# A change to a kernel

A Trainium2 kernel in Tile. Each change is traced through the code before it is run; then its result is given, and at the end why.

## The inputs

From the reference program:

~~~python
D_MODEL = 2048
BATCH = 1
SEQ = 256
DEPTH = 1
N_META = 16
POOL_WIDTH = D_MODEL // 2
POOL_WINDOWS = (2, 4, 8, 16)
N_POOL_GROUPS = len(POOL_WINDOWS)
POOL_GROUP_DIM = POOL_WIDTH // N_POOL_GROUPS
CONV_WIDTH = D_MODEL // 2
CONV_KERNEL = 31
D_FF = 4 * D_MODEL
IN_COLS = POOL_WIDTH + 2 * CONV_WIDTH + 2 * D_MODEL
RMS_EPS = 1e-6
LN_EPS = 1e-5
kernel_name = "hybrid_pool_conformer_gated_block"
_drawn_inputs = setup_inputs
def setup_inputs(seed: int = 0) -> dict:
    key = jax.random.key(seed)
    ks = jax.random.split(key, 24)
    f32 = jnp.float32
    n = lambda k, shape, s: jax.random.normal(k, shape, f32) * s
    gain = lambda k, shape: 1.0 + 0.05 * jax.random.normal(k, shape, f32)
    return {
        "x": jax.random.normal(ks[0], (BATCH, SEQ, D_MODEL), f32),
        "meta": n(ks[1], (N_META, D_MODEL), 1.0),
        "g_pre_mix": gain(ks[2], (DEPTH, D_MODEL)),
        "w_in": n(ks[3], (DEPTH, D_MODEL, IN_COLS), D_MODEL ** -0.5),
        "w_pool_grp": n(ks[4], (DEPTH, N_POOL_GROUPS, POOL_GROUP_DIM, POOL_GROUP_DIM), POOL_GROUP_DIM ** -0.5),
        "pool_scale": gain(ks[5], (DEPTH, POOL_WIDTH)),
        "w_pool_out": n(ks[6], (DEPTH, POOL_WIDTH, D_MODEL), POOL_WIDTH ** -0.5),
        "w_dw": n(ks[7], (DEPTH, CONV_KERNEL, CONV_WIDTH), CONV_KERNEL ** -0.5),
        "b_dw": n(ks[8], (DEPTH, CONV_WIDTH), 0.02),
        "conv_ln_g": gain(ks[9], (DEPTH, CONV_WIDTH)),
        "conv_ln_b": n(ks[10], (DEPTH, CONV_WIDTH), 0.02),
        "w_conv_out": n(ks[11], (DEPTH, CONV_WIDTH, D_MODEL), CONV_WIDTH ** -0.5),
        "w_o": n(ks[12], (DEPTH, D_MODEL, D_MODEL), D_MODEL ** -0.5),
        "g_post_mix": gain(ks[13], (DEPTH, D_MODEL)),
        "g_pre_mlp": gain(ks[14], (DEPTH, D_MODEL)),
        "w_up": n(ks[15], (DEPTH, D_MODEL, D_FF), D_MODEL ** -0.5),
        "w_down": n(ks[16], (DEPTH, D_FF, D_MODEL), D_FF ** -0.5),
        "g_post_mlp": gain(ks[17], (DEPTH, D_MODEL)),
    }
def setup_inputs(seed=0):
    import zlib
    import numpy as np
    out = dict(_drawn_inputs(seed))
    spreads = {}
    factors = {'b_dw': 3.682, 'conv_ln_b': 6.905}
    for name, (base, spread) in spreads.items():
        noise = np.random.default_rng([zlib.crc32(name.encode()), seed]).standard_normal(out[name].shape)
        drawn = base * np.exp(spread * noise) if base else spread * noise
        out[name] = __import__('jax').numpy.asarray(drawn.astype(out[name].dtype))
    for name, factor in factors.items():
        out[name] = (out[name] * factor).astype(out[name].dtype)
    return out
~~~

## The kernel

This version passes the check below. Parts that the changes do not touch are left out, as marked.

~~~python
from contextlib import ExitStack
import concourse.bass as bass
import concourse.tile as tile
from concourse import mybir
from concourse.masks import make_identity
from concourse._compat import with_exitstack
F32 = mybir.dt.float32
F32R = mybir.dt.float32r
I32 = mybir.dt.int32
AF = mybir.ActivationFunctionType
ALU = mybir.AluOpType
PSUM = bass.MemoryType.PSUM
P = 128
CK = 4
CW = 512
RMS_EPS = 1e-6
LN_EPS = 1e-5
class Plan:
# ... lines 19 to 25 left out
    def add(self, engine, cost, f, reads=(), writes=(), late=0.0):
        i = len(self.work)
        before = set()
        for b in reads:
            if b in self.writer:
                before.add(self.writer[b])
        for b in writes:
            before.update(self.readers.get(b, ()))
            if b in self.writer:
                before.add(self.writer[b])
        for b in reads:
            self.readers.setdefault(b, []).append(i)
        for b in writes:
            self.writer[b] = i
            self.readers[b] = []
        before.discard(i)
        self.work.append((engine, cost, f, sorted(before), late))
    def order(self):
        n = len(self.work)
        after = [[] for _ in range(n)]
        for i, (_, _, _, before, _) in enumerate(self.work):
# ... lines 47 to 49 left out
        for i, (engine, cost, _, _, _) in enumerate(self.work):
# ... lines 51 to 53 left out
        for i in reversed(range(n)):
            _, cost, _, _, late = self.work[i]
# ... lines 56 to 66 left out
        for _ in range(n):
# ... lines 68 to 76 left out
            e, cost, _, _, late = self.work[best]
# ... lines 78 to 96 left out
def hybrid_block(ctx: ExitStack, tc: tile.TileContext, ins: dict, out: bass.AP):
# ... lines 98 to 100 left out
    T, D = x.shape
    M = meta.shape[0]
    L = M + T
    NT = T // P
# ... lines 105 to 108 left out
    NG, GD, _ = w_grp.shape
# ... lines 110 to 119 left out
    FF = w_up.shape[1]
    PAD = TAPS - 1 - M
    assert PAD >= 0 and KP == KC == 8
    const = ctx.enter_context(tc.tile_pool(name="const", bufs=1))
    big = ctx.enter_context(tc.tile_pool(name="big", bufs=1))
    raws = ctx.enter_context(tc.tile_pool(name="raws", bufs=3))
    parts = ctx.enter_context(tc.tile_pool(name="parts", bufs=1))
    tmp = ctx.enter_context(tc.tile_pool(name="tmp", bufs=2))
# ... lines 128 to 134 left out
    def misc_tile(name):
        return psB.tile([P, CW], F32, tag="misc", name=name)
# ... lines 137 to 186 left out
    PF = 2 * CW
    NP = FF // PF
# ... lines 189 to 192 left out
    at = {"n": 0, "parts": 0}
# ... lines 194 to 200 left out
    def part_tile(tag, n, standing=False):
        key = f"{tag}{n % 3}"
        room = ready.pop(key) if key in ready else part_room(key, f"{tag}_{n}")
# ... lines 204 to 206 left out
    def open_chunk(loads=None):
        n = at["n"]
        at["n"] += 1
        src, (rows, width) = stream[n]
        raw = raws.tile([P, CK * CW], F32, tag="raw", name=f"raw_{n}")
        hi, lo = (part_tile(tag, at["parts"], n in standing_chunks) for tag in ("hi", "lo"))
        at["parts"] += 1
        flat, (raw, hi, lo) = raw, (t.rearrange("p (k c) -> p k c", k=rows) for t in (raw, hi, lo))
# ... lines 215 to 252 left out
    rb = const.tile([P, L], F32, name="rb")
# ... lines 254 to 313 left out
    for sign, base in ((1, 0), (-1, KD - 1)):
# ... lines 315 to 320 left out
        for _ in range(n):
# ... lines 322 to 357 left out
        src = x_in[:, t, sl]
        nc.scalar.activation(src, src, AF.Square, accum_out=ssq[:, t, b:b + 1])
# ... lines 360 to 366 left out
    def scale_roots():
# ... lines 368 to 374 left out
        sc["diag"] = [tmp.tile([P, L], F32R, tag="v", bufs=5, name=f"diag_{p}")
# ... lines 376 to 378 left out
        for t, at_, n in places:
            nc.vector.tensor_scalar_mul(hi[:, at_:at_ + n], ident[:, :n], r[:, t:t + 1])
        for t, at_, n in places:
# ... lines 382 to 384 left out
    def sum_rows(dst, parts):
        for n, part in enumerate(parts):
            nc.tensor.matmul(dst, ones, part, start=n == 0, stop=n == len(parts) - 1)
# ... lines 388 to 396 left out
    def mm2_high(acc, hi, act, k, cs, start, ts=slice(0, T), stop=False):
# ... lines 398 to 401 left out
    def mm2_low(acc, lo, act, k, cs, stop=False):
# ... lines 403 to 406 left out
        mm2_high(acc, hi, act, k, cs, first, stop=last)
        mm2_low(acc, lo, act, k, cs, stop=last)
# ... lines 409 to 430 left out
    def split(dst, k, src):
# ... lines 432 to 523 left out
    for _ in range(3):
# ... lines 525 to 551 left out
    GK = GD // P
# ... lines 553 to 568 left out
    def pool_items(g):
        w = 1 << g
        src = level(g - 1)[:, GK:, :] if g else z
        dst = level(g)
# ... lines 573 to 575 left out
        def add(q):
            at_ = first_col(g + q // GK) + lo_
            def f():
                nc.vector.tensor_add(dst[:, q:q + GK, at_:], src[:, q:q + GK, at_:],
                                     src[:, q:q + GK, at_ - w:L - w])
            return f
# ... lines 582 to 608 left out
        parts = []
# ... lines 610 to 668 left out
    after = []
# ... lines 670 to 742 left out
        dst = m[:, n * CK:(n + 1) * CK, :, t * P:(t + 1) * P]
# ... lines 744 to 775 left out
    later = {}
    class Norm:
# ... lines 778 to 785 left out
        def steps(self, t, last=None):
# ... lines 787 to 803 left out
    def square_of(src, norm, t, n, scale=1.0):
        junk = tmp.tile([P, CW], F32, tag="junk", bufs=1, name=f"sq_{norm}_{n}_{t}")
        nc.scalar.activation(junk, src, AF.Square, scale=scale, accum_out=norm[:, t, n:n + 1])
# ... lines 807 to 814 left out
    plan = Plan()
# ... lines 816 to 820 left out
    FORM_OF = {"3": SA4, "5": SA1, "6": SA2, "7": SA3}
    COLS_OF = {"P": 0, "R": 2}
    INTO = {"4": (1, 0), "2": (0, 0), "3": (0, 1), "5": (1, 1)}
    GIVES_O = {"1": [(0, 0, 1)], "6": [(0, 1, -1)], "7": [(1, 0, 1), (1, 1, -1)],
               "5": [(0, 1, 1)]}
    STEPS = "P2 X02 P1 P5 P3 P6 X03 R1 P7 X22 P4 X12 R3 R5 X13 R6 H R2 R7 X23 R4 X32 X33"
# ... lines 827 to 829 left out
    room_of[2] = raws.tile([P, CK * CW], F32, tag="raw", name="raw_o2")
# ... lines 831 to 836 left out
    steps = STEPS.split()
# ... lines 838 to 863 left out
    def loads_o():
        while wanted and free_rooms:
# ... lines 866 to 874 left out
            room = room_at[key] = free_rooms.pop(0)
# ... lines 876 to 881 left out
        src = source_o((0, COLS_OF[g] + 1))
# ... lines 883 to 890 left out
    def split_room(i, room, rows=CK, up=False):
        box, n, q = boxes.setdefault(i, {}), first_p + i, (first_p + i) % 3
        raw = room_of[room][:, :CK * CW]
# ... lines 894 to 903 left out
    def place_h1():
        later["h1"] = big.tile([P, NT, D], F32, tag="k8", bufs=2, name="h1")
# ... lines 906 to 908 left out
        plan.add("DVE", 2.22, lambda: nc.vector.tensor_add(a_, a_, b_),
                 reads=(f"raw{to}", f"raw{room}"), writes=(f"raw{to}",))
    def weights_o(i):
        s = steps[i]
        room = room_at[raw_key(s)]
# ... lines 914 to 930 left out
    def forms_o(f):
        dst, src, name = Sf[:, f[0], f[1]], A[:, f[0], f[1]], f"S{f[0]}{f[1]}"
        plan.add("ACT", 0.53, lambda: nc.scalar.copy(dst[:, :, 0, :], src), reads=("A",),
                 writes=(name,))
        plan.add("DVE", 0.62, lambda: nc.vector.tensor_sub(dst[:, :, 1, :], src,
                                                           f32(dst[:, :, 0, :])),
                 reads=("A", name), writes=(name,))
    def multiply(acc, box, form, start, stop, ks=range(CK)):
        for k in ks:
            for n, (a_, w_) in enumerate(((0, "hi"), (0, "lo"), (1, "hi"))):
# ... lines 941 to 944 left out
    begun = set()
    given = [0]
    gives = []
    def product_o(i):
        s = steps[i]
        q = (first_p + i) % 3
        parts_ = [f"hi{q}", f"lo{q}"]
        def add(bank, form, names, start, stop):
            begun.add(bank)
            plan.add("PE", 2.72, lambda: multiply(banks_o[bank], boxes[i], form, start, stop),
                     reads=parts_ + names, writes=(bank,))
        if s[0] == "X":
            n, kb = int(s[1]), int(s[2])
            for t in range(1 if i >= len(steps) - 2 else NT):
                bank = f"c{t}{n}"
                add(bank, m_block(t, kb), [f"m{kb}{t}"], bank not in begun, kb == 3)
            return
        g, n = s
        bank = "ab"["PR".index(g)] if n in "167" else "c%d%d" % (INTO[n][0], COLS_OF[g] + INTO[n][1])
        if n in A_OF:
            form, names = m_block(*A_OF[n]), []
        else:
            at_ = FORM_OF[n]
            form, names = (lambda k, a_: Sf[:, at_[0], at_[1], k, a_, :]), [f"S{at_[0]}{at_[1]}"]
        add(bank, form, names, n == "1" or bank not in begun, True)
        if n in GIVES_O:
# ... lines 971 to 973 left out
            assert all(j != j_ for j_, _, _ in gives)
            plan.add("ACT", 0.5, lambda: nc.scalar.copy(st, banks_o[bank]), reads=(bank,),
                     writes=(f"st{j}",))
        for t, c, sign in GIVES_O.get(n, ()):
            def f(name=f"c{t}{COLS_OF[g] + c}", add_=(nc.vector.tensor_add if sign > 0 else
                                                      nc.vector.tensor_sub)):
                add_(banks_o[name], banks_o[name], st)
            gives.append((j, f"c{t}{COLS_OF[g] + c}", lambda f=f, j=j, name=f"c{t}{COLS_OF[g] + c}":
                          plan.add("DVE", 0.62, f, reads=(f"st{j}",), writes=(name,))))
    def new_banks(make, *names):
        for name in names:
            def f(name=name):
                banks_o[name] = make(f"o_{name}")
            plan.add("PE", 0.0, f, writes=(name,) + (("mt0", "mt1") if make is misc_tile else ()))
    def m_last(t):
        f_pe, f_hi, f_lo = feature_steps(NB - 1, t, mt_of(NB - 1, t))
        plan.add("PE", 0.45, f_pe, writes=(f"mt{t}",))
        plan.add("ACT", 0.53, f_hi, reads=(f"mt{t}",), writes=(f"m3{t}",))
        plan.add("DVE", 0.62, f_lo, reads=(f"mt{t}", f"m3{t}"), writes=(f"m3{t}",))
    def load_g_mix():
        later["g_mix"] = g = big.tile([P, D], F32, tag="a", name="g_mix")
        nc.gpsimd.dma_start(g, ins["g_post_mix"].broadcast_to([P, D]))
    def evac_o(n, t, bank):
        plan.add("ACT", 0.65, lambda: square_of(banks_o[bank], norm1.ssq, t, n), reads=(bank,),
                 writes=("junk", f"ssq{t}"))
        plan.add("DVE", 0.62, lambda: last_factor(og[:, t, block(n)], banks_o[bank], n),
                 reads=(bank, "g_mix"), writes=(f"og{t}{n}",))
    new_banks(acc_tile, *(f"c{t}{n}" for n in range(NB - 1) for t in range(NT)))
    plan.add("DVE", 2.2, lambda: None, writes=[f"S{t}{h}" for t in range(2) for h in range(2)]
# ... lines 1003 to 1010 left out
    for i, s in enumerate(steps):
        for n in ((COLS_OF[s[0]], COLS_OF[s[0]] + 1) if s[0] in COLS_OF else (int(s[1]),)):
            last_step[n] = i
    for i, s in enumerate(steps):
        for w in range(max(i, 2), min(i + 3, len(steps))):
            if w not in boxes:
                weights_o(w)
        if s == "P1":
            new_banks(misc_tile, "a", "b")
        if s in ("R3", "R5", "X32", "X33") and "c03" not in made:
            made.append("c03")
            for t in range(NT):
                plan.add("PE", 0.0, lambda t=t: banks_o.update({f"c{t}3": acc_tile(f"o_c{t}3")}),
                         writes=(f"c{t}3", f"c{t}0"))
        product_o(i)
        for entry in list(gives):
            if entry[1] in begun:
                gives.remove(entry)
# ... lines 1029 to 1036 left out
        if i == max(last_step[n] for n in range(NB - 1)):
            for t in range(NT):
                plan.add("DVE", 0.4, lambda t=t: norm1.start(t), reads=(f"ssq{t}",),
                         writes=(f"v{t}",))
    assert not gives
    split_room(len(steps), room_at["U", 0], CK, True)
    at["parts"] = first_p + len(steps) + 1
    at["n"] += 3
    early = {}
    def split_early(n, tag, gone):
        raw = room_of[room_at["U", n]][:, :CK * CW]
        def high():
            early[n] = both = big.tile([P, 2, CK * CW], F32R, tag=tag, name=f"parts_up{n}")
            nc.scalar.copy(both[:, 0, :], raw)
        def low():
            nc.vector.tensor_sub(early[n][:, 1, :], raw, f32(early[n][:, 0, :]))
        name = f"raw{room_at['U', n]}"
# ... lines 1054 to 1056 left out
        plan.add("DVE", 2.22, low, reads=(name, f"early{n}"), writes=(f"early{n}",))
# ... lines 1058 to 1060 left out
    h1 = later["h1"]
    last_o = [banks_o["c03"], banks_o["c13"]]
    two = [boxes[len(steps) - 2], boxes[len(steps) - 1]]
    ups = [(boxes[len(steps)]["hi"], boxes[len(steps)]["lo"])]
# ... lines 1065 to 1067 left out
    def u2_tiles(t0, n, k0, nk):
        pt = misc_tile(f"ht_{t0}_{k0}").rearrange("p (k c) -> p k c", k=nk)
# ... lines 1070 to 1096 left out
    multiply(last_o[1], two[0], m_block(1, 2), False, False)
    multiply(last_o[1], two[1], m_block(1, 3), False, False, (0, 1))
    both(u2_tiles(0, 1, 0, CK))
    multiply(last_o[1], two[1], m_block(1, 3), False, True, (2, 3))
    square_of(last_o[1], norm1.ssq, 1, NB - 1)
    high, low = u2_tiles(0, 1, CK, CK)
    chain = norm1.steps(1)
# ... lines 1104 to 1106 left out
    for i, f in enumerate(chain[1:]):
# ... lines 1108 to 1113 left out
    def up_high(kc, t):
        for k in range(CK):
            for j, acc in enumerate(accs):
# ... lines 1117 to 1119 left out
    def up_low(kc):
        for k in range(CK):
            for j, acc in enumerate(accs):
# ... lines 1123 to 1152 left out
    A1, A2, S3, S1 = range(4)
    S2, S4 = 2, 3
    KH = PF // (2 * P)
    forms = []
    for b in range(2):
# ... lines 1158 to 1164 stand in the diff
    S2Q = S3Q
    def q_room(f):
        if f == S4Q and "s4" not in later:
            later["s4"] = tmp.tile([P, CW], F32, tag="junk", bufs=1, name="s4_q")
        return (later["s4"] if f == S4Q else F_raw[:, f, :]).rearrange("p (k t) -> p k t", k=KH)
    room_of = {}
    for b, tag in enumerate("ac"):
        room_of[b] = big.tile([P, CK * CW], F32, tag=tag, name=f"raw_{tag}")
# ... lines 1173 to 1205 stand in the diff
    def source(what, i):
        if what[0] == "U":
            h, pr, c = int(what[1]), "ab".index(what[2]), int(what[3])
            return columns(w_up, c * HALF[0], HALF[0], i * PF + h * CW + pr * HALF_CW, HALF)[0]
# ... lines 1210 to 1233 stand in the diff
            last_use[r] = n
    free_rooms = list(room_of)
    room_at = {}
    def load(r):
        src, (rows, width) = source(*r)
        room = room_at[r] = free_rooms.pop(0)
        ahead = len(room_at) <= 2
        plan.add("SP", 0.0 if ahead else 3.1, lambda: nc.sync.dma_start(
            room_of[room].rearrange("p (k c) -> p k c", k=rows), src),
            writes=(f"raw{room}",), late=len(room_at) if ahead else 3.6)
    def loads():
        while to_load and free_rooms:
            load(to_load.pop(0))
    split_at = {}
    first_n = at["parts"] - len(opened)
    slots = [(first_n + m_) % 3 for m_ in range(len(opened))]
    for m_, (hi_, lo_, _, _) in enumerate(opened):
        split_at[m_] = {"hi": hi_, "lo": lo_}
    FOURTH = 3
    wide_from = 1 + products.index("P5")
# ... lines 1254 to 1267 stand in the diff
        if "pair" not in later:
            later["pair"] = big.tile([P, 2, CK * CW], F32R, tag="k8", bufs=2, name="fourth_pair")
        return later["pair"][:, HALVES.index(tag), :]
    def split_raw(m_, room, names):
        box = split_at[m_] = {}
        q = slots[m_]
        up = products[m_][0] == "U"
        rows = HALF[0] if up else CK
        raw = room_of[room].rearrange("p (k c) -> p k c", k=rows)
        def high():
            box["hi"] = part_of("hi", m_, up).rearrange("p (k c) -> p k c", k=rows)
            nc.scalar.copy(box["hi"], raw)
        def low():
            box["lo"] = part_of("lo", m_, up).rearrange("p (k c) -> p k c", k=rows)
            nc.vector.tensor_sub(box["lo"], raw, f32(box["hi"]))
        plan.add("ACT", 1.83, high, reads=names, writes=(f"hi{q}",))
        plan.add("DVE", 2.22, low, reads=names + [f"hi{q}"], writes=(f"lo{q}",))
# ... lines 1285 to 1291 stand in the diff
                plan.add("DVE", 2.22, lambda a_=room_of[rooms[0]][:, :CK * CW],
                         b_=room_of[rooms[1]][:, :CK * CW]: nc.vector.tensor_add(a_, a_, b_),
                         reads=names, writes=names[:1])
            elif what[:5] == "bring":
                src, (rows, _) = source(what[6:], raws_[0][1])
# ... lines 1297 to 1299 left out
            else:
                split_raw(at_, rooms[0], names)
            for r in raws_:
                if last_use[r] == done:
                    free_rooms.append(room_at[r])
            loads()
    last_use_order = list(uses)
# ... lines 1307 to 1309 left out
    box2 = {}
    def square_h1(t, n):
        return lambda: square_of(h1[:, t, block(n)], ssq2, t, n)
    def mean2():
        box2["v"] = v = tmp.tile([P, NT], F32, tag="tot", name="tot2")
        nc.vector.reduce_sum(v, ssq2, axis=mybir.AxisListType.X)
        nc.vector.tensor_scalar(v, v, 1.0 / D, RMS_EPS, op0=ALU.mult, op1=ALU.add)
    def root2():
        box2["q"] = tmp.tile([P, NT], F32, tag="rs", bufs=1, name="rs_q_2")
        nc.scalar.activation(box2["q"], box2["v"], AF.Sqrt)
    def diag2():
        rsqrt(r2, box2["q"], box2["v"])
        bits, p_bits = (x_.bitcast(I32) for x_ in (r2, p2))
        nc.vector.tensor_scalar(p_bits, bits, EXPONENT, None, op0=ALU.bitwise_and)
        box2["diag"] = tmp.tile([P, T], F32R, tag="junk", bufs=1, name="diag2")
        for t in range(NT):
            nc.vector.tensor_scalar_mul(box2["diag"][:, t * P:(t + 1) * P], ident, p2[:, t:t + 1])
    def eps_of_scaled():
        nc.vector.tensor_scalar(eps2.bitcast(I32), r2.bitcast(I32), MANTISSA, ONE,
                                op0=ALU.bitwise_and, op1=ALU.bitwise_or)
        for _ in range(2):
            nc.vector.tensor_mul(eps2, eps2, eps2)
# ... lines 1332 to 1338 stand in the diff
            both_, f32(both_), rb[:, None, :T].broadcast_to([P, 2 * CK, T])),
            reads=("rb",), writes=(f"u2{g // 2}",))
    def up_pair(h, pr, i, accs, acc_names, s_name, s_tile):
        box = {}
        def half(j):
            def f():
                box[j] = tmp.tile([P, T], F32, tag="v", bufs=5, name=f"half_{h}{pr}{j}_{i}")
                nc.scalar.copy(box[j], accs[j][:, :T])
            return f
        def total(j):
            def f():
                if j == 0:
                    box["s"] = s_tile().rearrange("p (j t) -> p j t", j=2)
                nc.vector.tensor_add(box["s"][:, j, :], box[j], accs[j][:, T:])
            return f
        for j in range(2):
            plan.add("ACT", 0.28, half(j), reads=(acc_names[j],), writes=(f"t{j}",))
            plan.add("DVE", 0.35, total(j), reads=(acc_names[j], f"t{j}"), writes=(s_name,))
        rest = (h, pr, i, s_name, box)
        if "rb" in plan.writer:
            relu_squared(*rest)
        else:
            unscaled.append(rest)
    unscaled = []
    def relu_squared(h, pr, i, s_name, box):
        ks = slice(2 * pr, 2 * pr + 2)
        def relu_times():
            s = box["s"]
            nc.vector.scalar_tensor_tensor(s, s, 0.0, rb[:, None, :T].broadcast_to([P, 2, T]),
# ... lines 1368 to 1370 left out
        if i == 0:
            plan.add("DVE", 0.62, relu_times, reads=(s_name, "rb"), writes=(s_name,))
# ... lines 1373 to 1381 left out
        if i < NP - 1 and h == 0:
            plan.add("ACT", 0.3, lambda: nc.scalar.copy(q_(S1Q), a_(A2)),
                     reads=(s_name,), writes=(f"q1{pr}",))
            plan.add("DVE", 0.35, lambda: nc.vector.tensor_sub(q_(S3Q), a_(A1), a_(A2)),
                     reads=(s_name,), writes=(f"q3{pr}",))
        elif i < NP - 1:
            plan.add("DVE", 0.35, lambda: nc.vector.tensor_sub(q_(S1Q), q_(S1Q), a_(A2)),
                     reads=(s_name, f"q1{pr}"), writes=(f"q1{pr}",))
        if at_step[0] >= free_from(h, i - 1):
            into_forms(h, pr, i, s_name, box)
        else:
            deferred.append((h, pr, i, s_name, box))
    deferred = []
    at_step = [0]
    def free_from(h, i):
# ... lines 1397 to 1403 stand in the diff
            return box["s"].rearrange("p j (f t) -> p f j t", f=2)[:, :n]
        if i < NP - 1 and h == 1:
            def a_(f):
                return box["s"][:, :, f * P:(f + 1) * P]
            plan.add("DVE", 0.35, lambda: nc.vector.scalar_tensor_tensor(
                q_room(S2Q)[:, ks], q_room(S3Q)[:, ks], -1.0, a_(A2), op0=ALU.mult,
                op1=ALU.subtract), reads=(s_name, f"q3{pr}"), writes=(f"q3{pr}",))
            plan.add("DVE", 0.35, lambda: nc.vector.tensor_add(
                q_room(S4Q)[:, ks], a_(A1), q_room(S2Q)[:, ks]),
                reads=(s_name, f"q3{pr}", "junk"), writes=(f"q4{pr}",))
        plan.add("ACT", 0.1 + 0.215 * n, lambda: nc.scalar.copy(dst(0), src()), reads=(s_name,),
                 writes=(A,))
        plan.add("DVE", 0.08 + 0.27 * n, lambda: nc.vector.tensor_sub(dst(1), src(), f32(dst(0))),
                 reads=(s_name, A), writes=(A + "l",))
        if i == NP - 1:
            return
        if h == 0 and pr == 1:
            split_form(0, S3, "S3", S3Q, "q3")
        if h == 1 and pr == 1:
            split_form(0, S1, "S1", S1Q, "q1")
            split_form(1, S2, "S2", S2Q, "q3")
            split_form(1, S4, "S4", S4Q, "q4")
    def split_form(b, f, name, q, q_name):
        G = forms[b]
        src = [f"{q_name}{pr}" for pr in range(2)] + ["junk"] * (q == S4Q)
        plan.add("ACT", 0.53, lambda: nc.scalar.copy(G[:, f, :, 0, :], q_room(q)),
                 reads=src, writes=(name,))
        plan.add("DVE", 0.62, lambda: nc.vector.tensor_sub(
            G[:, f, :, 1, :], q_room(q), f32(G[:, f, :, 0, :])),
# ... lines 1433 to 1439 stand in the diff
            assert all(4 * i_ + 2 * h_ + pr_ > n - 4 for h_, pr_, i_, _, _ in deferred)
            up_pair(h, pr, i, accs, acc_names, f"s{n % 4}",
                    lambda: s_rooms[n % 4])
    s_rooms = [g2.rearrange("p a l -> p (a l)")[:, :CW]]
    s_rooms += [pairs_room[:, n, :] for n in range(3)]
    HALF_OF = {f"{g}{n}": h for g in "PQ" for n, h in enumerate((0, 1, 1, 1, 0, 1, 0), 1)}
    last_reader = {}
    for e, (s, i) in enumerate(steps):
        if s[0] in "PQXY":
            last_reader[HALF_OF[s] if s in HALF_OF else AT[s][0], i] = e
    def act_names(h, f):
        if f in (A1, A2):
            return [f"A{h}{pr}{l}" for pr in range(2) for l in ("", "l")]
        name = {(0, S3): "S3", (0, S1): "S1", (1, S2): "S2", (1, S4): "S4"}[h, f]
        return [name, name + "l"]
    def down(acc, box, h, f, start, stop, cs=slice(0, CW)):
        for k in range(KH):
            for n, (a_, w_) in enumerate(((0, "hi"), (0, "lo"), (1, "hi"))):
                nc.tensor.matmul(acc, forms[h][:, f, k, a_, :], box[w_][:, k, cs],
                                 start=start and k == 0 and n == 0,
                                 stop=stop and k == KH - 1 and n == 2, skip_group_check=True)
# ... lines 1461 to 1473 stand in the diff
        src, dst, name = banks[bank], F(t, n), f"F{t}{n}"
        def f():
            if first_:
                nc.vector.tensor_scalar_mul(dst, src, float(sign))
# ... lines 1478 to 1486 stand in the diff
        h, pr, c = int(s[1]), "ab".index(s[2]), int(s[3])
        pair = [banks["u0"], banks["u1"]]
        for j in range(2):
            def f(j=j):
                for k in range(HALF[0]):
                    kk = c * HALF[0] + k
                    mm2(pair[j], split_at[m_]["hi"], split_at[m_]["lo"], u2, (k, kk),
                        slice(j * P, (j + 1) * P), kk == 0, kk == KD - 1)
# ... lines 1495 to 1533 stand in the diff
                kk = 3 * CK + k
                cs = slice(j * P, (j + 1) * P)
                if kk < KD - 1:
                    mm2(accs[j], hi, lo, u2, (k, kk), cs, False, False)
                else:
                    mm2_low(accs[j], lo, u2, (k, kk), cs)
                    mm2_high(accs[j], hi, u2, (k, kk), cs, False, stop=True)
        return f
    q0 = (first_n - 1) % 3
    for j in range(4):
        plan.add("PE", 1.36, last_of_first(j), reads=(f"hi{q0}", f"lo{q0}"),
                 writes=(Z[j],))
# ... lines 1546 to 1551 left out
    plan.add("DVE", 0.4, mean2, reads=("ssq2",), writes=("v2",))
    plan.add("ACT", 0.3, root2, reads=("v2",), writes=("q2",))
    plan.add("DVE", 1.7, diag2, reads=("q2", "v2"), writes=("diag2",))
    for pr in range(2):
        up_done(0, pr, 0, accs[2 * pr:2 * pr + 2], Z[2 * pr:2 * pr + 2])
    m_ = 0
    tail = len(products) - 3
    for at_step[0], (s, i) in enumerate(steps):
        for rest in [rest for rest in deferred if at_step[0] > free_from(rest[0], rest[2] - 1)]:
# ... lines 1561 to 1588 stand in the diff
        if (s, i) == ("U1b1", 1):
            plan.add("DVE", 0.9, eps_of_scaled, reads=("diag2",), writes=("eps2",))
    room_g, *rooms_h, room_f = (free_rooms.pop(0) for _ in range(NT + 2))
    g_mlp = room_of[room_g][:, :D]
    Fx = room_of[room_f][:, :CK * CW].rearrange("p (t n c) -> p t n c", t=NT, n=2)
    plan.add("SP", 3.1, lambda: nc.sync.dma_start(g_mlp, ins["g_post_mlp"].broadcast_to([P, D])),
             writes=(f"raw{room_g}",), late=2.0)
    for t in range(NT):
# ... lines 1597 to 1603 stand in the diff
        half_ = c0 // (D // 2)
        c0, c1 = c0 - half_ * D // 2, c1 - half_ * D // 2
        room = Fx[:, t] if half_ else F_raw[:, 2 * t:2 * t + 2]
        return room.rearrange("p n c -> p (n c)")[:, c0:c1]
    def sum_of_squares(t, n):
        src, name = tokens_of(t, n)
        plan.add("ACT", 0.65, lambda: square_of(src, norm3.ssq, t, n), reads=(name,),
                 writes=("junk", f"ssq{t}{n}"))
    def times_g(t, n):
        src, name = tokens_of(t, n)
# ... lines 1614 to 1620 stand in the diff
        plan.add("DVE", 0.4, lambda: norm3.start(t, eps2[:, t:t + 1]),
                 reads=["eps2"] + [f"ssq{t}{n}" for n in range(NB - 1)], writes=(f"v{t}",))
    for t in range(NT):
# ... lines 1624 to 1633 stand in the diff
            pieces.remove(aside)
        def operands(c0, c1):
            dst = dst_of(t, c0, c1)
# ... lines 1637 to 1642 left out
        for n, (c0, c1) in enumerate(pieces):
            def f(n=n, c0=c0, c1=c1, queue=(nc.sync, nc.scalar)[(n + (aside is not None)) % 2]):
                if aside and n == 0:
                    later["aside"] = scaled_aside()
# ... lines 1647 to 1650 left out
                if aside and n == 1:
                    nc.sync.dma_start(*later["aside"])
            cols = [(c0, c1)] + [aside] * (aside is not None and n == 0)
            plan.add("DVE", 0.7, f, reads=[f"out{t}{b}" for a0, a1 in cols
                                           for b in range(a0 // CW, (a1 - 1) // CW + 1)]
                     + [f"r{t}", f"raw{rooms_h[t]}"])
    def last_of(w, s, t):
        h, n = AT[s]
        name, f = LAST_BANK[n, t], (A1, A2)[t]
        plan.add("PE", 2.72, lambda: down(banks[name], split_at[w], h, f, False, True),
                 reads=half_names(w) + act_names(h, f), writes=(name,))
    last_of(m_, "X2", 0)
    before_last(0)
    ends = [(m_ + 1, "X3"), (m_ + 2, "X4")]
# ... lines 1665 to 1668 left out
    plan.add("DVE", 1.5, lambda: norm3.finish(0), reads=("v0", f"ssq0{NB - 1}"), writes=("r0",))
    last_of(m_, "X2", 1)
    before_last(1)
    last_ssq = const.tile([P, 2], F32, name="last_ssq")
    half_v = const.tile([P, 1], F32, name="half_v")
    for e, cs in enumerate(col_halves):
# ... lines 1675 to 1684 stand in the diff
                                                           (NB - 1) * CW + cs.stop])
            v, q, r = norm3.v[:, 1], norm3.q[:, 1], norm3.r[:, 1]
            if e == 0:
# ... lines 1688 to 1691 left out
            nc.scalar.activation(q, last_ssq[:, 1:2], AF.Sqrt, scale=1.0 / D, bias=v)
            nc.vector.scalar_tensor_tensor(half_v, last_ssq[:, 1:2], -0.5 / D, half_v,
                                           op0=ALU.mult, op1=ALU.add)
# ... lines 1695 to 1701 stand in the diff
    plan.emit()
_INS = ["x", "meta", "g_pre_mix", "w_in", "w_pool_grp", "pool_scale", "w_pool_out", "w_dw",
        "b_dw", "conv_ln_g", "conv_ln_b", "w_conv_out", "w_o", "g_post_mix", "g_pre_mlp",
# ... lines 1705 to 1721 left out
~~~

## The check

Each version is built for the chip and then run in the instruction-level simulator with its race detector on. The run must end, and the outputs must be finite and agree with the reference within bounds. A version can fail by a data race, a semaphore race, a deadlock, NaN or inf, wrong values, a read of memory that it has not written, or a refusal by the build. The simulator fills memory that was never written with NaN and refuses most reads of bytes that still belong to an earlier tile. Tile gives a tile its slot at its first write; tiles of one tag take their slots in the order in which the code first writes them, while other ready work may be reordered; a deadlock over slots is found when the kernel is built.

## Change 1, to the kernel above

~~~diff
--- before.py
+++ after.py
@@ -1158,7 +1158,7 @@
         room = big.tile([P, b * LINE + KD * T], F32R, tag=f"s{b}", name=f"forms_{b}")
         forms.append(room[:, b * LINE:].rearrange("p (f k a t) -> p f k a t", f=4, k=KH, a=2))
     F_raw = big.tile([P, 8, CW], F32, tag="k8", bufs=2, name="F_raw")
-    F_AT = {(0, 1): 1, (1, 0): 2, (1, 1): 3, (0, 3): 4, (1, 2): 5, (1, 3): 6}
+    F_AT = {(0, 1): 1, (0, 0): 2, (1, 1): 3, (0, 3): 4, (0, 2): 5, (1, 3): 6}
     def F(t, n):
         return F_raw[:, F_AT[t, n], :]
     S3Q, S1Q, S4Q = 0, 7, 8
@@ -1173,33 +1173,37 @@
     for b in range(3):
         room_of[2 + b] = raws.tile([P, CK * CW], F32, tag="raw", name=f"raw_m{b}")
     banks = {"u0": acc_tile("bank_u0"), "u1": acc_tile("bank_u1")}
-    Z = ("zp1", "zp2", "zq1", "zq2")
+    Z = ("ap", "zp", "aq", "zq")
     for j in range(4):
         banks[Z[j]] = accs[j]
-    banks["a"] = misc_tile("bank_a")
-    banks["b"] = misc_tile("bank_b")
+    banks["bp"] = misc_tile("bank_bp")
+    banks["bq"] = misc_tile("bank_bq")
     ov = out[0].rearrange("(t p) d -> p t d", p=P)
     plan = Plan()
     FIRST_PIECE = "U1a0 U1a1 U1b0 R U1b1"
     PIECE = "U1b1"
-    PLAIN = "X3 P1 U0a0+ X1 U0a1+ X4 U0b0+ U0b1+ U1a0+ P5 add:P P6 U1a1+ P3 X2 P7 U1b0+ P4 P2"
-    BLOCKS = "P1 U0a0+ U0a1+ Q1 P5 P6 add:P P3 P7 P2 P4 Q5 U0b0+ U0b1+ Q3 Q6 add:Q U1a0+ U1a1+ Q7 U1b0+ Q2 Q4"
-    MODES = [PLAIN] + [BLOCKS] * (NP - 2)
+    EVEN = "P1 U0a0+ U0a1+ Q1 P5 P6 add:P P3 P7 P2 P4 Q5 U0b0+ U0b1+ Q3 Q6 add:Q U1a0+ U1a1+ Q7 U1b0+ Q2 Q4"
+    ODD = "P3 U0a0+ U0a1+ Q3 P2 P4 add:P P7 P6 P5 P1 Q2 U0b0+ U0b1+ Q4 Q7 add:Q U1a0+ U1a1+ Q6 U1b0+ Q5 Q1"
     LAST_PIECE = "Y1 U1b1 X1 Y3 Y2 Y4 X2 X3 X4"
     steps = []
     for i in range(NP):
-        text = ((FIRST_PIECE if i == 0 else PIECE) + " " + MODES[i] if i < NP - 1 else
+        text = ((FIRST_PIECE if i == 0 else PIECE) + " " + (EVEN, ODD)[i % 2] if i < NP - 1 else
                 LAST_PIECE)
         steps += [(s[:-1], i + 1) if s[-1] == "+" else (s, i) for s in text.split()]
     told = [s for s in steps if s[0] != "R" and s[0][:3] != "add"]
     products = [s for s, _ in told]
     col_halves = [slice(h * HALF_CW, (h + 1) * HALF_CW) for h in range(2)]
-    RAW_OF = {"P1": "B11", "P5": "B11", "P6": "B11", "P4": "B11", "P3": "B22", "P7": "B12",
-              "P2": "B21", "Q1": "X1", "Q5": "X1", "Q6": "X1", "Q4": "X1", "Q3": "X4",
-              "Q7": "X3", "Q2": "X2"}
-    SUM_FOR = {"P6": ("B11", "B22"), "P4": ("B11", "B21"), "Q6": ("X1", "X4"), "Q4": ("X1", "X2")}
-    BRINGS = {"P1": ("B11", "B12"), "Q1": ("X1", "X3"), "add:P": ("B12", "B22"),
-              "add:Q": ("X3", "X4")}
+    BLOCK = {"P": ("B11", "B12", "B21", "B22"), "Q": ("X1", "X3", "X2", "X4")}
+    RAW_OF, SUM_FOR, BRINGS, SPLIT_WITH = ([{}, {}] for _ in range(4))
+    for g, (b11, b12, b21, b22) in BLOCK.items():
+        for odd, by in enumerate(((b11, b21, b22, b11, b11, b11, b12),
+                                  (b11, b21, b22, b21, b12, b22, b22))):
+            RAW_OF[odd].update({f"{g}{n}": raw for n, raw in enumerate(by, 1)})
+        SUM_FOR[0].update({g + "6": [(b11, b22)], g + "4": [(b11, b21)]})
+        SUM_FOR[1].update({g + "4": [(b22, b11), (b21, b22)]})
+        BRINGS[0].update({g + "1": (b11, b12), "add:" + g: (b12, b22)})
+        BRINGS[1].update({g + "3": (b22, b12), "add:" + g: (b12, b11)})
+        SPLIT_WITH[1].update({g + "4": g + "7"})
     AT = {"B11": (0, 0), "B12": (0, 1), "B21": (1, 0), "B22": (1, 1),
           "Y1": (0, 0), "Y2": (1, 0), "Y3": (0, 1), "Y4": (1, 1),
           "X1": (0, 2), "X2": (1, 2), "X3": (0, 3), "X4": (1, 3)}
@@ -1210,24 +1214,32 @@
         h, n = AT[what]
         return columns(w_down, (i * 2 + h) * KH, KH, n * CW)[0]
     def raw_of(s, i):
-        return (RAW_OF.get(s, s), i)
+        return (RAW_OF[i % 2].get(s, s), i)
     uses = []
+    number = {}
+    for s, i in steps:
+        if s != "R" and s[:3] != "add":
+            number[s, i] = len(number)
     m_ = 0
     for s, i in steps:
         if s == "R":
             continue
         if m_ >= len(opened):
-            if s in SUM_FOR:
-                uses.append((m_, "sum", [(r, i) for r in SUM_FOR[s]]))
-            if s in RAW_OF or s[:3] != "add":
-                uses.append((m_, "split", [raw_of(s, i)]))
-            if s in BRINGS:
-                to, what = BRINGS[s]
-                uses.append((m_, "bring " + what, [(to, i)]))
+            odd = i % 2
+            ahead_ = SPLIT_WITH[odd].get(s)
+            if ahead_:
+                uses.append((m_, "split", [raw_of(ahead_, i)], number[ahead_, i]))
+            for two in SUM_FOR[odd].get(s, ()):
+                uses.append((m_, "sum", [(r, i) for r in two], None))
+            if s[:3] != "add" and s not in SPLIT_WITH[odd].values():
+                uses.append((m_, "split", [raw_of(s, i)], m_))
+            if s in BRINGS[odd]:
+                to, what = BRINGS[odd][s]
+                uses.append((m_, "bring " + what, [(to, i)], None))
         m_ += s[:3] != "add"
     last_use = {}
     to_load = []
-    for n, (_, _, raws_) in enumerate(uses):
+    for n, (_, _, raws_, _) in enumerate(uses):
         for r in raws_:
             if r not in last_use:
                 to_load.append(r)
@@ -1254,14 +1266,18 @@
     oldest = [first_n % 3, (first_n + 1) % 3, (first_n + 2) % 3]
     oldest = oldest[len(opened):] + oldest[:len(opened)]
     before = {}
+    slots += [None] * (len(products) - len(slots))
+    ahead_of = {number[s, i]: number[SPLIT_WITH[i % 2][s], i] for s, i in told
+                if s in SPLIT_WITH[i % 2]}
     for m_ in range(len(opened), len(products)):
         if m_ == wide_from:
             oldest.insert(0, FOURTH)
-        slot = next(q for q in oldest if q != FOURTH or products[m_][0] != "U")
-        oldest.remove(slot)
-        oldest.append(slot)
-        before[m_] = max((e for e, q in enumerate(slots) if q == slot), default=-1)
-        slots.append(slot)
+        for w in ([ahead_of[m_]] if m_ in ahead_of else []) + [m_] * (slots[m_] is None):
+            slot = next(q for q in oldest if q != FOURTH or products[w][0] != "U")
+            oldest.remove(slot)
+            oldest.append(slot)
+            before[w] = max((e for e, q in enumerate(slots) if q == slot), default=-1)
+            slots[w] = slot
     def part_of(tag, m_, standing):
         if slots[m_] != FOURTH:
             return part_tile(tag, slots[m_], standing)
@@ -1285,7 +1301,7 @@
     def weights(m_):
         while uses and uses[0][0] <= m_:
             done = len(last_use_order) - len(uses)
-            at_, what, raws_ = uses.pop(0)
+            _, what, raws_, at_ = uses.pop(0)
             rooms = [room_at[r] for r in raws_]
             names = [f"raw{r}" for r in rooms]
             if what == "sum":
@@ -1332,7 +1348,7 @@
         nc.vector.reciprocal(eps2, eps2)
         nc.vector.tensor_scalar(eps2, eps2, RMS_EPS, None, op0=ALU.mult)
     def rows2():
-        sum_rows(banks["b"][:, :T], [box2["diag"]])
+        sum_rows(banks["bq"][:, :T], [box2["diag"]])
     def scale_u2(g):
         both_ = u2[:, g * CK:(g + 1) * CK].rearrange("p k a t -> p (k a) t")
         plan.add("DVE", 2.22, lambda: nc.vector.tensor_mul(
@@ -1397,7 +1413,7 @@
         return max(last_reader.get((h_, i), -1) for h_ in range(h + 1))
     def into_forms(h, pr, i, s_name, box):
         G, A, ks = forms[h], f"A{h}{pr}", slice(2 * pr, 2 * pr + 2)
-        n = 2 if h or i == NP - 1 or "X1" in MODES[i] else 1
+        n = 2 if h or i == NP - 1 else 1
         def dst(part):
             return G[:, A1:A1 + n, ks, part, :]
         def src():
@@ -1433,7 +1449,7 @@
             reads=src + [name], writes=(name + "l",))
     def up_done(h, pr, i, accs, acc_names):
         if i == 0:
-            t, n = ((0, 1), (1, 0), (1, 1), (1, 2))[2 * h + pr]
+            t, n = ((0, 1), (0, 0), (1, 1), (0, 2))[2 * h + pr]
             up_pair(h, pr, i, accs, acc_names, f"F{t}{n}", lambda: F(t, n))
         else:
             n = 4 * i + 2 * h + pr
@@ -1461,13 +1477,14 @@
     FORM = {"P1": (0, A1), "P2": (1, A1), "P3": (1, S4), "P4": (1, A2), "P5": (0, S1),
             "P6": (1, S2), "P7": (0, S3)}
     FORM.update({"Q" + s[1]: f for s, f in FORM.items()})
-    BANK_OF = {"6": "a", "7": "a", "4": "a", "5": "b", "3": "b"}
+    BANK_OF = dict(zip("1674532", "aaaabbz"))
     COL0 = {"P": 0, "Q": 2}
-    GIVES = {"6": (0, 1, -1), "7": (1, 1, -1), "4": (1, 0, 1), "5": (1, 1, 1), "3": (0, 1, 1)}
+    GIVES = ({"1": (0, 0, 1), "6": (0, 1, -1), "7": (1, 1, -1), "5": (1, 1, 1)},
+             {"6": (0, 0, -1), "7": (0, 1, 1), "4": (1, 1, 1), "3": (1, 1, -1)})
     given = set()
     begun = set()
     def bank_of(s):
-        return BANK_OF.get(s[1]) or f"z{s[0].lower()}{s[1]}"
+        return BANK_OF[s[1]] + s[0].lower()
     def give(bank, t, n, sign=1):
         first_ = (t, n) not in given
         given.add((t, n))
@@ -1478,9 +1495,9 @@
             else:
                 (nc.vector.tensor_add if sign > 0 else nc.vector.tensor_sub)(dst, dst, src)
         plan.add("DVE", 0.62, f, reads=(bank, name), writes=(name,))
-    def merge(dst, src, t, n, add_):
-        plan.add("DVE", 0.62, lambda: add_(banks[dst], F(t, n), banks[src]),
-                 reads=(src, f"F{t}{n}"), writes=(dst,))
+    def merge(bank, t, n):
+        plan.add("DVE", 0.62, lambda: nc.vector.tensor_add(banks[bank], F(t, n), banks[bank]),
+                 reads=(bank, f"F{t}{n}"), writes=(bank,))
     def half_names(m_):
         return [f"hi{slots[m_]}", f"lo{slots[m_]}"]
     def product_up(m_, s, i):
@@ -1495,39 +1512,27 @@
             plan.add("PE", 2.72, f, reads=half_names(m_) + [f"u2{c}"], writes=(f"u{j}",))
         if c == 1:
             up_done(h, pr, i, pair, ("u0", "u1"))
-    FIRST_BANK = {(2, 0): "zq2", (2, 1): "zq1", (3, 0): "a", (3, 1): "b"}
-    LAST_BANK = {(0, 0): "zp2", (0, 1): "b", (1, 0): "a", (1, 1): "zp1",
-                 (2, 0): "zq2", (2, 1): "u1", (3, 0): "u0"}
+    LAST_BANK = {(0, 0): "zp", (0, 1): "ap", (1, 0): "bp", (1, 1): "u0",
+                 (2, 0): "zq", (2, 1): "aq", (3, 0): "bq"}
     def product_plain(m_, s, i):
         h, n = AT[s]
         for t, f in ((0, A1), (1, A2)):
-            name = (FIRST_BANK if i == 0 else LAST_BANK)[n, t]
+            name = LAST_BANK[n, t]
             plan.add("PE", 2.72, lambda t=t, f=f, name=name: down(
-                banks[name], split_at[m_], h, f, h == 0 and (i == 0 or name in ("a", "b", "zp1")), True),
+                banks[name], split_at[m_], h, f, h == 0 and name == "u0", True),
                 reads=half_names(m_) + act_names(h, f), writes=(name,))
-            if h == 1 and (n, t) not in ((0, 0), (2, 0)) and (i == 0 or n < 2):
+            if h == 1 and n < 2 and name != "ap":
                 give(name, t, n)
     def product_block(m_, s, i):
         h, f = FORM[s]
         bank = bank_of(s)
-        start = s[1] in "65" or bank not in begun and bank != "zq2"
+        start = bank not in begun
         begun.add(bank)
         plan.add("PE", 2.72, lambda: down(banks[bank], split_at[m_], h, f, start, True),
                  reads=half_names(m_) + act_names(h, f), writes=(bank,))
-        if s[1] in GIVES:
-            t, n, sign = GIVES[s[1]]
+        if s[1] in GIVES[i % 2]:
+            t, n, sign = GIVES[i % 2][s[1]]
             give(bank, t, n + COL0[s[0]], sign)
-    def merge_first():
-        for g, room, name in (("p", S3Q, "q3"), ("q", S1Q, "q1")):
-            dst, src, held = banks[f"z{g}2"], banks[f"z{g}1"], F_raw[:, room, :]
-            names = (f"{name}0", f"{name}1")
-            plan.add("ACT", 0.53, lambda held=held, src=src: nc.scalar.copy(held, src),
-                     reads=(f"z{g}1",), writes=names)
-            plan.add("DVE", 0.62, lambda dst=dst, held=held: nc.vector.tensor_add(dst, dst, held),
-                     reads=(f"z{g}2",) + names, writes=(f"z{g}2",))
-        give("zp1", 0, 1, -1)
-        give("zp1", 1, 0)
-        give("zp1", 1, 1, -1)
     def last_of_first(j):
         def f():
             for k in range(CK):
@@ -1561,28 +1566,27 @@
             deferred.remove(rest)
             into_forms(*rest)
         if s == "R":
-            plan.add("PE", 0.9, rows2, reads=("diag2",), writes=("b",))
-            plan.add("DVE", 0.4, lambda: nc.vector.tensor_copy(rb[:, :T], banks["b"][:, :T]),
-                     reads=("b",), writes=("rb",))
+            plan.add("PE", 0.9, rows2, reads=("diag2",), writes=("bq",))
+            plan.add("DVE", 0.4, lambda: nc.vector.tensor_copy(rb[:, :T], banks["bq"][:, :T]),
+                     reads=("bq",), writes=("rb",))
             for rest in unscaled:
                 relu_squared(*rest)
             continue
         if s[:3] == "add":
             continue
         for w in range(m_, min(m_ + 4, len(products))):
-            if before.get(w, -1) >= m_:
+            if max(before.get(w, -1), before.get(ahead_of.get(w), -1)) >= m_:
                 break
             weights(w)
         if m_ >= tail:
             break
         if i == NP - 1 and (s[0] != "U" or s == "U1b1") and "merged" not in later:
-            later["merged"] = merge_first()
+            later["merged"] = True
+            merge("zq", 0, 2)
+            merge("bq", 0, 3)
         {"U": product_up, "X": product_plain, "P": product_block, "Y": product_plain,
          "Q": product_block}[s[0]](m_, s, i)
         m_ += 1
-        if (s, i) == ("U1b1", NP - 1):
-            merge("u0", "zq1", 0, 3, nc.vector.tensor_sub)
-            merge("u1", "zq1", 1, 2, nc.vector.tensor_add)
         if (s, i) == ("U1b1", 0):
             for g in range(KD // CK):
                 scale_u2(g)
@@ -1597,7 +1601,7 @@
         plan.add("SP", 3.1, lambda t=t: nc.sync.dma_start(room_of[rooms_h[t]][:, :D], kept[:, t]),
                  reads=("h1",), writes=(f"raw{rooms_h[t]}",), late=2.0)
     def tokens_of(t, n):
-        if (t, n) in ((0, 1), (1, 0), (1, 1)):
+        if (t, n) in ((0, 0), (0, 1), (1, 1)):
             return F(t, n), f"F{t}{n}"
         return banks[LAST_BANK[n, t]], LAST_BANK[n, t]
     def dst_of(t, c0, c1):
@@ -1614,7 +1618,8 @@
         plan.add("DVE", 0.62, lambda: nc.vector.tensor_mul(
             dst_of(t, n * CW, (n + 1) * CW), src, g_mlp[:, block(n)]),
             reads=(name, f"raw{room_g}"), writes=[f"out{t}{n}"] + (
-                ["q30", "q31", "S3"] if (t, n) == (0, 0) else [name] if n < 2 else [f"raw{room_f}"]))
+                ["q30", "q31", "S3"] if (t, n) == (0, 0) else ["F00"] if (t, n) == (1, 0) else
+                [name] if n < 2 else [f"raw{room_f}"]))
     def before_last(t):
         sum_of_squares(t, NB - 2)
         times_g(t, NB - 2)
@@ -1624,10 +1629,10 @@
         for n in range(NB - 2):
             sum_of_squares(t, n)
             times_g(t, n)
+    ENDS = ("u1", "u0")
     for e, cs in enumerate(col_halves):
-        plan.add("DVE", 0.35, lambda e=e, cs=cs: nc.vector.tensor_sub(
-            banks["ab"[e]][:, cs], F(1, 3)[:, cs], banks["zq1"][:, cs]), reads=("zq1", "F13"),
-            writes=("ab"[e],))
+        plan.add("DVE", 0.35, lambda e=e, cs=cs: nc.vector.tensor_copy(
+            banks[ENDS[e]][:, cs], F(1, 3)[:, cs]), reads=("F13",), writes=(ENDS[e],))
     def finish_down(t, cuts, aside=None):
         pieces = list(zip(cuts, cuts[1:]))
         if aside:
@@ -1675,10 +1680,10 @@
         for w, s in ends:
             h = AT[s][0]
             plan.add("PE", 1.36, lambda w=w, h=h, e=e, cs=cs: down(
-                banks["ab"[e]][:, cs], split_at[w], h, A2, False, h == 1, cs),
-                reads=half_names(w) + act_names(h, A2), writes=("ab"[e],))
+                banks[ENDS[e]][:, cs], split_at[w], h, A2, False, h == 1, cs),
+                reads=half_names(w) + act_names(h, A2), writes=(ENDS[e],))
         def half_done(e=e, cs=cs):
-            s_ = banks["ab"[e]][:, cs]
+            s_ = banks[ENDS[e]][:, cs]
             junk = tmp.tile([P, CW], F32, tag="junk", bufs=1, name=f"sq_last_{e}")
             nc.scalar.activation(junk[:, cs], s_, AF.Square, accum_out=last_ssq[:, e:e + 1])
             nc.vector.tensor_mul(Fx[:, 1, 1, cs], s_, g_mlp[:, (NB - 1) * CW + cs.start:
@@ -1695,7 +1700,7 @@
             nc.vector.reciprocal(r, q)
             nc.vector.scalar_tensor_tensor(q, r, half_v, r, op0=ALU.mult, op1=ALU.mult)
             nc.vector.scalar_tensor_tensor(r, q, 1.5, r, op0=ALU.add, op1=ALU.mult)
-        plan.add("DVE", 1.2, half_done, reads=("ab"[e], "v1"),
+        plan.add("DVE", 1.2, half_done, reads=(ENDS[e], "v1"),
                  writes=("junk", "v1", f"raw{room_f}", "out13") + (("r1",) if e else ()))
     finish_down(0, range(0, D + 1, CW))
     finish_down(1, (0, CW, D // 2, D // 2 + CW, D - HALF_CW, D), (CW, D // 2))
~~~

### Trace

1. The diff in order.
   - `F_AT` renames rooms 2 and 5 of `F_raw` from (1,0),(1,2) to (0,0),(0,2).
   - `Z` and the two misc banks become `ap zp aq zq bp bq`.
   - Piece 0's PLAIN text goes, and EVEN and ODD alternate.
   - `RAW_OF`, `SUM_FOR`, `BRINGS` get a version per parity, and `SPLIT_WITH` is new.
   - `uses` has a fourth field. Slot assignment takes the ahead split. `weights` unpacks four.
   - `rows2` uses `bq`. `into_forms` takes `n=1` for h=0 in piece 0. `up_done` uses the new F names.
   - `BANK_OF`, `GIVES`, `merge`, `LAST_BANK`, `start`, the loop guard, `tokens_of`, the `times_g` writes and `ENDS` change. `merge_first` is removed.

2. What the products are. The forms code gives S1=A21−A22, S3=A11−A21, S2=−S3−A22, S4=A12+S2. EVEN weights: P1 B11; P5 B11+B12; P6 B11+B12+B22; P7 B12+B22; P3 B22; P2 B21; P4 the sum of all four. This takes "bring" as adding the second block; its body is partly left out, but the old signs fit that. The products give C00=P1+P2, C01=−(P1+P6)+P5+P3, C10=P1+P6+P7+P4, C11=−(P1+P6+P7)+P5.

3. Does ODD form the same weights? P3 splits B22, then brings B12 into it. P2 splits B21. At P4 the use list runs: split B22+B12 for P7; `(b22,b11)` makes B22+B12+B11; `(b21,b22)` makes all four; split for P4. `add:P` makes B12+B11, which P5 reads as `b12`. P6 reads `b22` and P1 reads `b11`, which the sums never write (`writes=names[:1]`). All seven weights match. Q goes through the same loop with X1, X3, X2, X4.

4. Banks are now started once (`start = bank not in begun`) and never restarted. Does the carry poison the gives? NP = 8192/1024 = 8, so block pieces are 0..6 and the last is EVEN. Let A be bank a before a piece.
   - F00: EVEN +(A+P1), ODD −(A+P4+P7+P6). Pieces 0 and 1 leave −(P4+P7+P6) of both; piece 6 adds all earlier A plus its P1, so the total is ΣP1.
   - F01: EVEN −(A+P1+P6), ODD +(A+P4+P7). It ends at −Σ(P1+P6).
   - F11: EVEN −(A+P1+P6+P7) and +(B+P5), ODD +(A+P4) and −(B+P3). It ends at −Σ(P1+P6+P7)+ΣP5.
   - Left in banks: a=C10, b=Σ(P5+P3), z=ΣP2.

   The telescoping closes because the count of pieces is odd.

5. Last piece. `LAST_BANK` puts C00 in zp, C10 in ap, C01 in bp, C11 in u0 (started by Y3), C02 in zq, C12 in aq and C03 in bq. Y2 gives zp to F00; Y4 gives bp to F01 and u0 to F11; ap is read directly. `merge("zq",0,2)` and `merge("bq",0,3)` are added at Y1, after piece 6's gives. C13 is F13 copied to `ENDS` and accumulated there. Every output block is covered once.

6. Do matmuls without start accumulate onto the vector-written data in zq, bq, u1, u0? The Trainium skill's PSUM page says bits change only by TensorE, and a matmul without `first_mm` adds where the bit is set. zq and bq were filled by block products over 512 columns. u1 was filled by up products, of which `[:, :T]` and `[:, T:]` are both read, so 512 columns. u0 was filled by Y3/Y4 over 512. All bits are set. `merge` has one PSUM input and an fp32 output, which VectorE may do. The copy to `u0` is ordered behind give's read through the name `u0`.

7. First use of banks. `ap` holds an up half first; `half` and `total` read it under that name, so P1's write waits. The same holds for zp, aq, zq. bq: rows2 writes, rb copies, Q5 starts it later under the name `bq`. bp's first writer is P5, with start.

8. F rooms in piece 0. Two of the `s` tiles, those under the renamed F00 and F02, sit at rooms 2 and 5. `give(...,0,0)` overwrites F00 at P1; are the forms already read? `free_from(h,-1)` is −1, so `into_forms` is added at once, or at R for the unscaled ones. Reads of F00 therefore precede, and P1 itself needs A00/A01. F02 is first given by Q1, after U1b1. Closed.

9. `n=1` for h=0 leaves A2 of half 0 unwritten in blocks. FORM uses (0,A1),(0,S1),(0,S3) and (1,·) only, so nothing reads it; the last piece has n=2.

10. Deferred forms. In ODD the last reader of half 0 is Q1, the final step, so the h=0 forms of i+1 wait until step U1b1. At U1b0, n=4i+2 and h0 pr0 has 4i > 4i−2; at U1b1 4i > 4i−1. The assertion holds. The list order h0pr0, h0pr1, h1pr0 keeps S3's read of q3 before S2 overwrites it. P3 of an odd piece needs S4, which U1b1's `up_done` adds just before.

11. Slots. For P4, w runs over P7 then P4; two distinct slots move to the back of `oldest`. P7 later sees `slots[m_]` set and adds none. The guard `max(before.get(w),before.get(ahead_of.get(w),-1)) >= m_` tests both; at w=m_ both are below m_, so `weights(m_)` always proceeds. The next user of P7's slot has before = number of P7, and breaks until that product is added. No slot cycle.

12. Raw rooms, five. ODD at P4: B22, X4, B21, B11 = 4. After `add:P`: B22, X4, B11, B12 = 4. Q4: X4, X2, X1. EVEN: B11, X1, B22, B12 = 4, then B21 with B22 and B12 freed. Loads follow first use, so `room_at` has its key.

13. `wide_from` moves earlier, to P6 of piece 0, and `fourth_pair` is the second user of tag `k8` (2 slots) after h1. Can its first write precede h1's last reads? The P6 split waits for the sum into B11, which waits for P5's split of B11, whose slot waits on an earlier up product; that one reads u2, scaled by rb, which follows diag2 and ssq2. So the squares of h1 come first. The copy of h1 to `kept` is in lines left out.

14. Tail. `times_g(1,0)` writes room 2, which is F00, declared as `["F00"]`; its readers for t=0 are added earlier. (0,0) writes room 0 under q30, q31, S3. (0,1) and (1,1) stay in place in rooms 1 and 3.

15. Forecast: no fault found. The riskiest access is the accumulation into banks never restarted, closed by the alternating signs of `GIVES` with piece 6 EVEN. What remains open is hidden lines that unpack `uses`, and the release of h1.

Verdict before the run: it passes the check (chance of passing: 85 in 100).

### Result

The version passed the check.

## Why change 1 passed

A near version deadlocked:

~~~text
DeadlockException: Deadlock detected!
Tile hi_0_5427 (needed by I-5428, InstTensorCopy from kernel.py::1291) is waiting for a slot of tag 'hi0' of pool 'parts' (bufs=1); all of that tag's slots are held by hi_0_5400.
If the tiles on a line above must be live at the same time, raise bufs= for their tag or give some of them another tag.
  line 1719, in kernel: with tile.TileContext(nc) as tc:
~~~

From that version to this one:

~~~diff
--- before.py
+++ after.py
@@ -1267,12 +1267,16 @@
     oldest = oldest[len(opened):] + oldest[:len(opened)]
     before = {}
+    slots += [None] * (len(products) - len(slots))
+    ahead_of = {number[s, i]: number[SPLIT_WITH[i % 2][s], i] for s, i in told
+                if s in SPLIT_WITH[i % 2]}
     for m_ in range(len(opened), len(products)):
         if m_ == wide_from:
             oldest.insert(0, FOURTH)
-        slot = next(q for q in oldest if q != FOURTH or products[m_][0] != "U")
-        oldest.remove(slot)
-        oldest.append(slot)
-        before[m_] = max((e for e, q in enumerate(slots) if q == slot), default=-1)
-        slots.append(slot)
+        for w in ([ahead_of[m_]] if m_ in ahead_of else []) + [m_] * (slots[m_] is None):
+            slot = next(q for q in oldest if q != FOURTH or products[w][0] != "U")
+            oldest.remove(slot)
+            oldest.append(slot)
+            before[w] = max((e for e, q in enumerate(slots) if q == slot), default=-1)
+            slots[w] = slot
     def part_of(tag, m_, standing):
         if slots[m_] != FOURTH:
@@ -1572,5 +1576,5 @@
             continue
         for w in range(m_, min(m_ + 4, len(products))):
-            if before.get(w, -1) >= m_:
+            if max(before.get(w, -1), before.get(ahead_of.get(w), -1)) >= m_:
                 break
             weights(w)
~~~

The change could most easily break where ODD splits P7's weights ahead of P4's: `SPLIT_WITH[1]` puts P7's split among the uses of P4, so `weights` for P4 writes two part slots, and P7's comes first. Each `hi` and `lo` key has one buffer (`parts` has bufs=1), so a split may be added only after the product that reads the slot's old tile.

The near version handed out slots in product order and tested only `before.get(w, -1) >= m_`, the limit for P4's own slot. P7's slot came next in the rotation, so its previous reader could still be an unadded product. The split then stood ahead of that product. In the plan a later reader of `hi0` comes after the split, while the split's first write waits for the old tile, which that reader still needs; `tc.manual_schedule()` keeps each engine's queue in the emitted order, so work that the reader needs likely stands behind the split. The message shows the slot side of this cycle: `hi_0_5427` waits for tag `hi0`, held by `hi_0_5400`. That the waiting split is P7's or Q7's is likely; the message does not name the product.

Two lines keep it right. `for w in ([ahead_of[m_]] if m_ in ahead_of else []) + ...` gives P7 its slot before P4, in split order. `max(before.get(w, -1), before.get(ahead_of.get(w), -1)) >= m_` holds both back until both old readers are added. The rule comes from the code and the message.

On a chip. No chip run of this version is shown, and a pass in the simulator leaves that open.

The trace in hindsight. The forecast was right. Step 11 decided it: it walks the slots P7 then P4 and shows the guard testing both limits, the very lines whose absence deadlocked the near version. Step 15 nevertheless calls the never-restarted banks the riskiest access.

Step 10 is false at "at U1b0, n=4i+2": U1b0 has c=0 and calls no `up_done`; n=4i+2 belongs to U1a1 (h=1, pr=0). Its conclusion stands, since 4i > 4i−2.

Step 2 ("bring") and step 13 (h1's copy to `kept`) rested partly on left-out lines. The pass settles, for the simulator, the two open doubts of step 15: the hidden lines that unpack `uses`, and h1's release before `fourth_pair`. The sums of steps 2 to 4 recount correctly.

To carry over. When a change lets one product's weights be split at an earlier product's turn, check that slots are assigned in split order and that the guard tests the previous reader of every slot that turn writes.
